# Two-layer network with Hyena convolution, attention and feed-forward blocks

A Trainium2 kernel in Tile, and a series of changes to it. Each change is traced through the code, then its result is given.

The kernel runs a Hyena layer and an attention layer, each with a feed-forward part, over 512 latent and 128 context tokens held as five blocks of 128. Large products go through `mm3`, which takes operands split into a high and a low F32R part and adds three matmuls in PSUM; `TokenPass.run` walks the contraction tiles, calls hooks between them and hands each finished block to `done`. In `attention`, two key/value passes and two query passes leave their blocks in `zb`, hooks normalise and transpose them, and a loop of 32 steps then computes scores and values. Working tiles come from tags with few slots, such as `small` (5), `act` (4) and `qkvb` (2). The framework derives the waits between engines from the tile accesses, and a slot passes on only when every access of its earlier tile is done.

## The inputs

The reference program's inputs, by name, type and shape:

~~~text
x_prompt: float32 [1, 128, 1024]
x_sample: float32 [1, 512, 1024]
cache_k: float32 [1, 1, 256, 2, 128]
cache_v: float32 [1, 1, 256, 2, 128]
c: float32 [1, 1024]
c_ctx: float32 [1024]
w_mod: float32 [2, 1024, 6144]
b_mod: float32 [2, 6144]
ln_g: float32 [2, 2, 1024]
ln_b: float32 [2, 2, 1024]
hy_in_w: float32 [1, 1024, 3072]
hy_in_b: float32 [1, 3072]
hy_short_w: float32 [1, 3, 3072]
hy_short_b: float32 [1, 3072]
hy_pos_w1: float32 [1, 33, 64]
hy_pos_b1: float32 [1, 64]
hy_pos_w2: float32 [1, 2, 64, 64]
hy_pos_b2: float32 [1, 2, 64]
hy_pos_wout: float32 [1, 64, 2048]
hy_freq: float32 [1, 64]
hy_filt_bias: float32 [1, 1024]
hy_out_w: float32 [1, 1024, 1024]
hy_out_b: float32 [1, 1024]
at_qkv_w: float32 [1, 1024, 1536]
at_qkv_b: float32 [1, 1536]
at_q_gain: float32 [1, 128]
at_k_gain: float32 [1, 128]
at_o_w: float32 [1, 1024, 1024]
at_o_b: float32 [1, 1024]
ff_in_w: float32 [2, 1024, 5632]
ff_in_b: float32 [2, 5632]
ff_conv_w: float32 [2, 3, 5632]
ff_conv_b: float32 [2, 5632]
ff_out_w: float32 [2, 2816, 1024]
ff_out_b: float32 [2, 1024]
~~~

## The kernel

This version passes the check below. Parts that the changes do not touch are left out, as marked.

~~~python
import math
from contextlib import ExitStack
import numpy as np
import concourse.bacc as bacc
import concourse.bass as bass
import concourse.tile as tile
from concourse import bass_utils, mybir
from concourse.masks import make_identity
F32 = mybir.dt.float32
F32R = mybir.dt.float32r
I32 = mybir.dt.int32
AF = mybir.ActivationFunctionType
ALU = mybir.AluOpType
AX = mybir.AxisListType
P = 128
D = 1024
KD = D // P
L = 512
LC = 128
NT = L + LC
FF = 2816
KF = FF // P
WC = 644
WO = 642
C0 = 514
ALPHA = 4.0 ** 0.25
SCALE = 128.0 ** -0.5
TWO_PI = 2.0 * math.pi
MAGIC = 1.5 * 2.0 ** 23
TURN = float(np.nextafter(np.float32(TWO_PI), np.float32(0.0)))
LAT3 = (0, 1, 2)
REST = (3, 4)
ALL5 = (0, 1, 2, 3, 4)
def shape_constants():
# ... lines 35 to 61 left out
    def blocks(m):
        return m.reshape(m.shape[0], 2, P, 256).transpose(2, 0, 1, 3).astype(f4)
# ... lines 64 to 68 left out
    cols = np.tile(np.arange(64), L // 64).astype(f4)
# ... lines 70 to 77 left out
COLS = {}
def laid_out(x):
    def col(a):
        return a.reshape(-1, P).T
    def dup(a):
        return np.concatenate([a, a]).reshape(P, 1)
# ... lines 84 to 124 left out
class Parts:
    def __init__(self, pool, name, kt, m, n, offs, spare=None):
        self.spare = spare
        self.pool, self.name, self.m, self.n, self.offs = pool, name, m, n, offs
        self.tiles = [pool.tile([P, m, n], F32, tag=f"{name}{i}", name=f"{name}{i}") for i in range(kt // m)]
    def at(self, k):
        return self.tiles[k // self.m][:, k % self.m]
    def four(self, g):
        return self.tiles[g]
    def part(self, k, m, toks):
        lo = self.offs[toks[0]]
        n = self.offs[toks[-1]] + P - lo
        return self.tiles[k // self.m][:, k % self.m:k % self.m + m, lo:lo + n], n
    def views(self, th, tl, toks):
        lo = self.offs[toks[0]]
        return {i: (th[:, self.offs[i] - lo:self.offs[i] - lo + P], tl[:, self.offs[i] - lo:self.offs[i] - lo + P]) for i in toks}
    def rest(self, b, k):
        src, n = self.part(k, 2, REST)
        c = k // self.m
        if k % self.m == 0:
            tag = f"{self.name}{c - 1}" if c else f"{self.name}s"
            self.split = (self.spare[0] if self.spare is not None and not c else self.pool).tile([P, 2, self.m, n], F32R, tag=tag, name=f"{self.name}r{c}")
# ... lines 147 to 150 left out
class Keep:
    def __init__(self, h, groups, acts):
        self.h, self.groups, self.acts = h, groups, acts
    def whl(self, g, wk, n):
        if g not in self.groups:
            return None
        s = self.groups.index(g)
        return [t().rearrange("p k t -> p (k t)")[:, s * 1024:(s + 1) * 1024].rearrange("p (m n) -> p m n", m=wk)
                for t in (lambda: self.h()[2], lambda: self.h()[3])]
    def act(self, k):
        if k not in self.acts:
            return None
        s = self.acts.index(k)
        return [self.h()[i][:, s:s + 1] for i in (0, 1)]
class TokenPass:
# ... lines 166 to 195 left out
    def begin(self):
        p = self.before
        kept = p.keep.groups if p.keep else []
        self.ws = {g: p.ws[g] for g in p.ring + kept}
        gs = p.ring + [g for g in range((self.kt + self.wk - 1) // self.wk) if g not in self.ws] + kept
        self.order = [k for g in gs for k in range(g * self.wk, min((g + 1) * self.wk, self.kt))]
    def prep(self, j):
        if self.order is None:
            self.begin()
        while self.next <= min(j, self.kt - 1):
# ... lines 206 to 213 left out
            while self.rest and (self.due + self.lag <= k or self.next == self.kt) and self.due < self.kt:
                self.rests.update(self.rest(self.due))
                self.due += 2
    def run(self, done, hooks, follow=None, early=None):
        b, kt, nn = self.b, self.kt, self.nn
        ahead = self.ahead
        outs = {(i, n): b.ps1() for i in self.toks for n in range(nn)}
        def product(j, i):
            k = self.order[j]
            (wh, wl), parts = self.parts[k]
            ah, al = parts[i]
            for n in range(nn):
                cs = slice(n * 512, (n + 1) * 512)
                b.mm3(outs[i, n], ah, al, wh[:, k % self.wk, cs], wl[:, k % self.wk, cs], j == 0, j == kt - 1)
        for j in range(kt - self.tail):
            self.prep(j + ahead)
            if follow and j + ahead >= kt:
                follow.prep(j + ahead - kt)
            for f in hooks.get(j, ()):
                f()
            for i in self.toks:
                product(j, i)
        self.prep(kt - 1)
        if follow:
            follow.prep(1)
        if early:
            early()
        for t, i in enumerate(self.toks):
            for f in hooks.get(f"t{t}", ()):
                f()
            for j in range(kt - self.tail, kt):
                product(j, i)
            done(i, [outs[i, n] for n in range(nn)])
class Build:
    def __init__(self, ctx, tc, io):
        self.ctx, self.tc, self.nc, self.io = ctx, tc, tc.nc, io
        self.n = 0
        self.cst = self.pool(ctx, "cst")
        self.wp = self.pool(ctx, "wp")
        self.sp = self.pool(ctx, "sp")
        self.open_psum()
        self.dram = ctx.enter_context(tc.tile_pool(name="dram", bufs=1, space=bass.MemoryType.DRAM))
    def uid(self, s):
        self.n += 1
        return f"{s}_{self.n}"
    def pool(self, stack, name, side=None, bufs=1, space=None):
        kw = {"space": space} if space else {}
        return stack.enter_context(self.tc.tile_pool(name=name, bufs=bufs, side=side, reuse_waits="tile", **kw))
    def open_psum(self):
        self.psum_stack = ExitStack()
        self.p1 = self.pool(self.psum_stack, "p1", bufs=8, space=bass.MemoryType.PSUM)
    def ps1(self):
        return self.p1.tile([P, 512], F32, tag="p1", name=self.uid("p1"))
    def raw(self, shape):
        return self.wp.tile(shape, F32, tag="raw", name=self.uid("raw"), bufs=3)
    def whl(self, shape):
        return self.wp.tile(shape, F32R, tag="whl", name=self.uid("whl"), bufs=6)
    def small(self, shape, dt=F32):
        return self.sp.tile(shape, dt, tag="small", name=self.uid("small"), bufs=5)
    def act_tile(self, shape, dt=F32R):
        return self.sp.tile(shape, dt, tag="act", name=self.uid("act"), bufs=4)
    def tiny(self, shape, tag):
        return self.cst.tile(shape, F32, tag=tag, name=self.uid(tag), bufs=1 if shape[1] > 4 else 2)
    def split(self, full, hi, lo, lo_eng=None):
        self.nc.scalar.copy(out=hi, in_=full)
        (lo_eng or self.nc.vector).tensor_tensor(out=lo, in0=full, in1=hi.bitcast(F32), op=ALU.subtract)
    def mm3(self, out, sh, sl, mh, ml, start, stop):
        mm = self.nc.tensor.matmul
        mm(out, lhsT=sh, rhs=mh, start=start, stop=False)
        mm(out, lhsT=sh, rhs=ml, start=False, stop=False)
        mm(out, lhsT=sl, rhs=mh, start=False, stop=stop)
    def vec(self, name):
        a, b = COLS[name]
        return self.cols[:, a:b]
    def setup(self):
        nc, io, cst = self.nc, self.io, self.cst
        self.cols = cst.tile([P, io["cols"].shape[1]], F32, name="cols")
        nc.sync.dma_start(out=self.cols, in_=io["cols"])
        self.ident = cst.tile([P, P], F32, name="ident")
        make_identity(nc, self.ident)
        self.condT = cst.tile([P, KD, 32], F32, name="condT")
        nc.gpsimd.memset(self.condT, 0.0)
        a = COLS["c"][0]
        nc.scalar.activation(self.condT[:, :, 0:2], self.cols[:, a:a + 16].rearrange("p (i k) -> p k i", i=2), AF.Silu)
        for l in range(2):
            t = self.vec(f"bm{l}")
            nc.gpsimd.tensor_scalar_add(t[:, 8:24], t[:, 8:24], 1.0)
            nc.gpsimd.tensor_scalar_add(t[:, 32:48], t[:, 32:48], 1.0)
        self.turns = cst.tile([P, 1], F32, name="turns")
        nc.vector.tensor_scalar_mul(self.turns, self.vec("freq"), 1.0 / TWO_PI)
        self.modsT = [cst.tile([P, 2, 48], F32, name=f"modsT{l}") for l in range(2)]
        self.zs = []
        for i in range(3):
            t = self.sp.tile([P, WC], F32, name=f"zs{i}")
            nc.gpsimd.memset(t[:, 0:1], 0.0)
            nc.gpsimd.memset(t[:, 513:515], 0.0)
            nc.gpsimd.memset(t[:, 643:644], 0.0)
            self.zs.append(t)
        self.nz = 0
        self.stores = []
    def ln_g(self, l, j):
        return self.vec("ln_g")[:, (2 * l + j) * 8:(2 * l + j + 1) * 8]
    def ln_b(self, l, j):
        return self.vec("ln_b")[:, (2 * l + j) * 8:(2 * l + j + 1) * 8]
    def out_b(self, l, j):
        return self.vec("fob")[:, 8 * l:8 * l + 8] if j else self.vec("aob" if l else "hob")
    def mod(self, l, i, chunk):
        return self.modsT[l][:, i, chunk * 8:(chunk + 1) * 8]
    def mods_units(self, l, rounds, apart=True):
        nc = self.nc
        for r in rounds:
            ps = None
            for k in range(KD):
                if ps is None:
                    ps = self.ps1()
                raw = self.raw([P, 2048])
                nc.sync.dma_start(out=raw, in_=self.io["w_mod"][l, k * P:(k + 1) * P, r * 2048:(r + 1) * 2048])
                for j in range(4):
                    nc.tensor.matmul(ps[32 * j:32 * j + 32, :], lhsT=self.condT[:, k, :],
                                     rhs=raw[:, j * 512:(j + 1) * 512], start=(k == 0), stop=(k == KD - 1),
                                     skip_group_check=True, tile_position=(0, 32 * j))
                if k == KD - 1:
                    sb = self.small([P, 512])
                    nc.scalar.copy(out=sb, in_=ps)
                    if apart:
                        yield
                    pt = self.ps1()
                    for q in range(4):
                        nc.tensor.transpose(out=pt[:, q * P:(q + 1) * P], in_=sb[:, q * P:(q + 1) * P], identity=self.ident)
                    v = pt.rearrange("p (q j i) -> p i j q", q=4, i=32)
                    for i in range(2):
                        nc.vector.tensor_tensor(
                            out=self.modsT[l][:, i, r * 16:(r + 1) * 16].rearrange("p (j q) -> p j q", q=4),
                            in0=v[:, i], in1=self.vec(f"bm{l}")[:, r * 16:(r + 1) * 16].rearrange("p (j q) -> p j q", q=4),
                            op=ALU.add)
                yield
    def to_dram_rows(self, vecs, n, name):
# ... lines 351 to 355 left out
        d = self.dram.tile([n, D], F32, name=name)
        nc.sync.dma_start(out=d.rearrange("n (k p) -> (n k) p", p=P), in_=sb)
        return d
    def derive(self, l):
        nc = self.nc
        v = self.cst.tile([P, 9, 8], F32, tag="derv", name=f"derv{l}", bufs=1)
        tmp = self.cst.tile([P, 8], F32, tag="dtmp", name=f"dtmp{l}", bufs=1)
# ... lines 363 to 376 left out
    def derive_next(self):
        nc = self.nc
        v = self.cst.tile([P, 3, 8], F32, name="dervn")
        tmp = self.cst.tile([P, 8], F32, tag="dtmp", name="dtmpn", bufs=1)
# ... lines 381 to 387 left out
    def h_scalars(self, g, b, l, shift, scale, name):
        nc = self.nc
        a = self.cst.tile([P, 2, 8], F32, name=name + "a")
        s = self.cst.tile([P, 2, 8], F32, name=name + "b")
# ... lines 392 to 396 left out
    def bcast(self, pool, dram_row, bufs=3):
        t = pool.tile([P, D], F32, tag="bc", name=self.uid("bc"), bufs=bufs)
        self.nc.sync.dma_start(out=t, in_=dram_row.broadcast_to([P, D]))
        return t
    def open_h(self, stack, ffn=None):
        hp = self.pool(stack, self.uid("hp"), side="right")
        if ffn is not None:
            self.fv = hp.tile([P, 220], F32, name=f"fv{ffn}")
            self.nc.sync.dma_start(out=self.fv, in_=self.io["fv"][ffn])
        return tuple(hp.tile([P, KD, n], F32R, name=self.uid(s)) for s, n in (("hhA", 384), ("hlA", 384), ("hhB", 256), ("hlB", 256)))
    def h_part(self, h, i):
        if i < 3:
            return h[0], h[1], slice(i * P, (i + 1) * P)
        return h[2], h[3], slice((i - 3) * P, (i - 2) * P)
# ... lines 411 to 466 left out
    def fm_load(self, w):
        raw = self.raw([P, KD, 256])
        self.nc.sync.dma_start(out=raw, in_=w)
        return raw
# ... lines 471 to 483 left out
    def fm_chunk(self, ws, hh, hl, n):
        ps = self.ps1()
        for k in range(KD):
            self.mm3(ps[:, :n], *ws[k], hh[:, k], hl[:, k], k == 0, k == KD - 1)
        return ps
    def fm_tile(self, raw, half, h):
        ws = self.fm_weights(raw, half)
        return self.fm_chunk(ws, h[0], h[1], 384), self.fm_chunk(ws, h[2], h[3], 256)
    def fm_tiles(self, parts, h, pending, ws=None):
        a = []
        ws = ws or [self.fm_weights(*p) for p in parts]
        for j, w in enumerate(ws):
            a.append(self.fm_chunk(w, h[0], h[1], 384))
            if j and pending:
                pending.pop(0)()
        return [(x, self.fm_chunk(w, h[2], h[3], 256)) for x, w in zip(a, ws)]
# ... lines 500 to 513 left out
    def tm_pass(self, act, kt, w, nn, toks, lo_eng, before=None, **kw):
        return TokenPass(self, act, kt, w, nn, toks, lo_eng, before, **kw)
    def act_split(self, full):
        def act(k, m, toks, th=None, tl=None):
            src, n = full.part(k, m, toks)
            if th is None:
                th, tl = self.act_tile([P, m, n]), self.act_tile([P, m, n])
            self.split(src, th, tl)
            return [full.views(th[:, j], tl[:, j], toks) for j in range(m)]
        return act, lambda k: full.rest(self, k)
# ... lines 524 to 533 left out
    def out_projection(self, passes, xs, gates, finish, hooks=None, final=None, early=None, mid=None, after=None, at=None):
        nc, whole = self.nc, len(passes) == 2
        def done(i, ps, n0=0, between=None):
            g = gates()[1 if i == 4 else 0]
            ts = []
# ... lines 539 to 545 left out
            for t, cs in ts:
                nc.vector.tensor_tensor(out=xs[i][:, cs], in0=xs[i][:, cs], in1=t, op=ALU.add)
        def last(i, ps):
            done(i, ps, 0 if whole else 1, mid if i == 4 else None)
            if final:
                final(i, *self.layer_stats([xs[i]]), 0)
            else:
                self.layer_norms([xs[i]], True)
# ... lines 554 to 561 left out
        return [lambda i=i: finish(i, xs[i]) for i in REST]
    def carry(self, xs, d, eng, tile, single=False):
        for r, op, part in ((0, ALU.mult, xs), (1, ALU.add, xs[:4]), (2, ALU.add, xs[4:])):
            t = tile([P, D])
            self.nc.sync.dma_start(out=t, in_=d[r:r + 1, :].broadcast_to([P, D]))
            for x in part:
                eng.tensor_tensor(out=x, in0=x, in1=t, op=op)
                if single:
                    yield
            if not single:
                yield
    def sin_layer(self, parts, rhs, b):
        nc = self.nc
        n = len(parts) * 320
        u = self.small([P, n])
        for i, w in enumerate(parts):
            ps = self.ps1()
            nc.tensor.matmul(ps[:, 0:320], lhsT=w, rhs=rhs, start=True, stop=True)
            nc.vector.tensor_scalar(out=u[:, 320 * i:320 * i + 320], in0=ps[:, 0:320], scalar1=b, scalar2=self.turns,
                                    op0=ALU.add, op1=ALU.mult)
        t = self.small([P, n])
        nc.vector.tensor_scalar(out=t, in0=u, scalar1=MAGIC, scalar2=-MAGIC, op0=ALU.add, op1=ALU.add)
        nc.vector.tensor_tensor(out=u, in0=u, in1=t, op=ALU.subtract)
        out = self.small([P, n])
        nc.scalar.activation(out, u, AF.Sin, scale=TURN)
        return out
    def filter_mlp(self, fp):
# ... lines 589 to 595 left out
        hs = fp.tile([P, NT], F32R, name="hs")
        nc.scalar.copy(out=t[64:128, :], in_=h[64:128, :])
        nc.vector.tensor_copy(out=hs[0:64, :], in_=h[0:64, :])
        nc.vector.tensor_tensor(out=hs[64:128, :], in0=h[64:128, :], in1=t[64:128, :].bitcast(F32), op=ALU.subtract)
        self.hs = hs
    def filter_consts(self, fp):
        nc, io = self.nc, self.io
        self.fch = fp.tile([P, 4, 2, 256], F32R, name="fch")
        self.fcl = fp.tile([P, 4, 2, 256], F32R, name="fcl")
        t = self.raw([P, 4, 2, 256])
        nc.sync.dma_start(out=t, in_=io["k_flt"])
        for m in range(4):
            self.split(t[:, m], self.fch[:, m], self.fcl[:, m], nc.gpsimd)
        self.fcd = fp.tile([P, 2, P], F32, name="fcd")
        nc.sync.dma_start(out=self.fcd, in_=io["k_cdft"][:, 0:2])
    def filter_weights(self, fp, g):
        nc, io = self.nc, self.io
        raw = fp.tile([P, 2, 256], F32, tag="wor", name=f"wor{g}", bufs=2)
        nc.sync.dma_start(out=raw, in_=io["wout"][:, g])
        dec = fp.tile([P, 5, 256], F32, tag="dec", name=f"dec{g}", bufs=2)
        nc.sync.dma_start(out=dec, in_=io["k_decay"][:, g])
        fb = fp.tile([1, 256], F32, tag="fb", name=f"fb{g}", bufs=2)
        nc.sync.dma_start(out=fb, in_=io["filt_bias"][:, g * 256:(g + 1) * 256])
        sd = self.act_tile([P, 2, 256], F32)
        nc.gpsimd.tensor_tensor(out=sd[:, 0], in0=raw[:, 0], in1=raw[:, 1], op=ALU.add)
        nc.gpsimd.tensor_tensor(out=sd[:, 1], in0=raw[:, 1], in1=raw[:, 0], op=ALU.subtract)
        sh = fp.tile([P, 512], F32R, tag="wsh", name=f"wsh{g}", bufs=1)
        sl = fp.tile([P, 512], F32R, tag="wsl", name=f"wsl{g}", bufs=1)
        self.split(sd.rearrange("p a c -> p (a c)"), sh, sl, nc.gpsimd)
        return sh, sl, dec, fb
    def filter_taps(self, fp, g, ws):
        nc = self.nc
        sh, sl, dec, fb = ws
        th, tl, tctx = [], [], None
        for t in (0, 1, 2, 3, 4):
            ps = self.ps1()
            lhs = self.hs[:, t * P:(t + 1) * P]
            nc.tensor.matmul(ps, lhsT=lhs, rhs=sh, start=True, stop=False)
            nc.tensor.matmul(ps, lhsT=lhs, rhs=sl, start=False, stop=True)
            kt = fp.tile([P, 2, 256], F32, tag="ktc" if t == 4 else "kt", name=f"kt{g}_{t}", bufs=2 if t == 4 else 3)
            nc.vector.tensor_tensor(out=kt, in0=ps.rearrange("p (a c) -> p a c", a=2),
                                    in1=dec[:, t:t + 1].broadcast_to([P, 2, 256]), op=ALU.mult)
            if t in (0, 4):
                z = fp.tile([1, 256], F32, tag="z0", name=f"z0_{g}_{t}", bufs=1)
                nc.vector.tensor_tensor(out=z, in0=kt[0:1, 0], in1=kt[0:1, 1], op=ALU.subtract)
                nc.vector.scalar_tensor_tensor(out=kt[0:1, 0], in0=z, scalar=0.5, in1=fb, op0=ALU.mult, op1=ALU.add)
            if t == 4:
                tctx = kt
            else:
                a = fp.tile([P, 2, 256], F32R, tag=f"kth{t}", name=f"kth{g}_{t}", bufs=2)
                b = fp.tile([P, 2, 256], F32R, tag=f"ktl{t}", name=f"ktl{g}_{t}", bufs=2)
                self.split(kt, a, b, nc.gpsimd if t % 2 else None)
                th.append(a)
                tl.append(b)
        return th, tl, tctx
    def store(self):
        for dst, src in self.stores:
            self.nc.sync.dma_start(out=dst, in_=src)
        self.stores = []
    def filter_spectrum(self, fp, g, kst, taps):
# ... lines 656 to 658 left out
        d = self.dram.tile([P, 5, 512], F32, name=f"Kd{g}")
        kst[g] = d
        def piece(j):
            return self.act_tile([P, 512], F32)
        for part in range(2):
# ... lines 664 to 673 left out
            nc.scalar.copy(out=ta, in_=pa)
            for j, op in ((2 * part, ALU.add), (2 * part + 1, ALU.subtract)):
                k = piece(j)
                nc.vector.tensor_tensor(out=k, in0=ta, in1=pb, op=op)
                self.stores.append((d[:, j], k))
            if part == 0:
                yield
                self.store()
        pc = self.ps1()
        for part in range(2):
            nc.tensor.matmul(pc[:, part * 256:(part + 1) * 256], lhsT=self.fcd[:, part], rhs=tctx[:, part], start=True, stop=True)
        k = piece(4)
        nc.scalar.copy(out=k, in_=pc)
        self.stores.append((d[:, 4], k))
    def first_h(self, h):
        nc = self.nc
        a, b = self.modsT[0][:, :, 8:16], self.modsT[0][:, :, 0:8]
        for k0 in range(0, KD, 3):
            m = min(3, KD - k0)
            raw = self.raw([P, m, NT])
            nc.sync.dma_start(out=raw, in_=self.io["xt"][:, k0:k0 + m])
# ... lines 695 to 717 left out
    def hyena(self, h, xy, fill, kst, hy, ready, before, xs):
# ... lines 719 to 723 left out
        for d in range(2):
            ch = hy.tile([P, 2, 2, 256], F32R, name=f"dfth{d}")
            cl = hy.tile([P, 2, 2, 256], F32R, name=f"dftl{d}")
# ... lines 727 to 729 left out
        cd = hy.tile([P, 4, P], F32, name="cdft")
        nc.sync.dma_start(out=cd, in_=io["k_cdft"])
        (fh, fl), (ih, il) = cons
        def tile_of(part, g, half):
            if (part, g) not in raws:
                raws[part, g] = self.fm_load(io["hy_in"][4 * part + g])
            return raws[part, g], half
        def conv(part, g, half, ps=None):
            if ps is None:
                ps = self.fm_tile(*tile_of(part, g, half), h)
            next(fill, None)
            return self.conv_tile(ps, self.vec("hv"), part * 8 + 2 * g + half, 24)
        class Group:
            pass
        def begin(g):
            q = Group()
            q.eo, q.uc = {}, {}
            q.K = hy.tile([P, 5, 512], F32, tag="K", name=f"Kr{g}")
            nc.sync.dma_start(out=q.K, in_=kst[g])
            return q
        def gated(q, half, t1, tv):
# ... lines 751 to 753 left out
            uc = hy.tile([P, P], F32, tag="uc", name=self.uid("uc"), bufs=2)
            nc.vector.tensor_tensor(out=uc, in0=t1[:, C0:WO], in1=tv[:, C0:WO], op=ALU.mult)
            eo = hy.tile([P, 2, 256], F32, tag="eo", name=self.uid("eo"), bufs=2)
# ... lines 757 to 759 left out
        def turn(q, half):
# ... lines 761 to 770 left out
            eh = hy.tile([P, 4, 256], F32R, tag="eh", name=self.uid("eh"))
            el = hy.tile([P, 4, 256], F32R, tag="el", name=self.uid("el"))
            ec = hy.tile([P, 256], F32, tag="ec", name=self.uid("ec"))
# ... lines 774 to 777 left out
        def spectrum(g, q):
            eh, el, ec = q.e
            K = q.K
            zh = hy.tile([P, 4, 2, 256], F32R, tag="zh", name=self.uid("zh"))
            zl = hy.tile([P, 4, 2, 256], F32R, tag="zl", name=self.uid("zl"))
            def dft(out, m, b0):
                for f in range(2):
                    fs = slice(f * P, (f + 1) * P)
                    for t in range(2):
                        self.mm3(out[:, f * 256:(f + 1) * 256], fh[:, m, t, fs], fl[:, m, t, fs],
                                 eh[:, b0 + t], el[:, b0 + t], t == 0, t == 1)
            def product(o, ka, a, kb, b, op):
                m1 = self.small([P, 512])
                m2 = self.small([P, 512])
                nc.vector.tensor_tensor(out=m1, in0=a, in1=K[:, ka], op=ALU.mult)
                nc.vector.tensor_tensor(out=m2, in0=b, in1=K[:, kb], op=ALU.mult)
                nc.vector.tensor_tensor(out=m1, in0=m1, in1=m2, op=op)
                self.split(m1, zh[:, o].rearrange("p f c -> p (f c)"), zl[:, o].rearrange("p f c -> p (f c)"))
# ... lines 796 to 808 left out
            yc = hy.tile([P, 2, 256], F32, tag="yc", name=self.uid("yc"))
# ... lines 810 to 819 left out
        def inverse(g, z, x0s):
            zh, zl, yc = z
            for half in range(2):
# ... lines 823 to 833 left out
                T = self.act_tile([P, 256], F32)
# ... lines 835 to 880 left out
    def ffn_first(self, l, part):
        w, v = self.io["ff_in"][l], self.nc.vector
        if part == 0:
            rg, rv = self.fm_load(w[0]), self.fm_load(w[11])
            self.first = [[(rg, 0), (rv, 0), (rg, 1), (rv, 1)], []]
        parts, ws = self.first
        for j in ((0,), (1, 2), (3,))[part]:
            ws.append(self.fm_weights(*parts[j], j == 0, v))
    def ffn_in(self, l, h, hid, fill, pending, late, ready, ahead):
        nc = self.nc
        w = self.io["ff_in"][l]
# ... lines 892 to 914 left out
    def qkv_pass(self, h, c, toks, before=None):
        def act(k, m, toks):
            r = {}
            for i in toks:
                hh, hl, cs = self.h_part(h, i)
                r[i] = (hh[:, k, cs], hl[:, k, cs])
            return [r]
        return self.tm_pass(act, KD, self.io["qkv"][c], 1, toks, self.nc.vector, before, tail=4)
    def attention(self, h, hstack, ap, oT, outs, pending, first, xs):
        nc, io, tc = self.nc, self.io, self.tc
        kTh = ap.tile([P, 2, 768], F32R, name="kTh")
        kTl = ap.tile([P, 2, 768], F32R, name="kTl")
        vh = ap.tile([P, 6, 256], F32R, name="vh")
        vl = ap.tile([P, 6, 256], F32R, name="vl")
        qT = oT
        kc = ap.tile([P, 2, P], F32, name="kc")
        vc = ap.tile([P, 256], F32, name="vc")
        st = ExitStack()
        rp2 = ap
        rp = self.pool(st, "rope")
        gains, tabs, qb = [], [], {}
        def bias(c0):
            qb[c0] = rp.tile([P, 512], F32, tag="qkvb", name=f"qkvb{c0}", bufs=2)
            nc.sync.dma_start(out=qb[c0], in_=io["qkv_b"][:, c0:c0 + 512].broadcast_to([P, 512]))
        def prepare():
            bias(1024)
            bias(0)
            cs, sn = self.act_tile([P, 4, P], F32), self.act_tile([P, 4, P], F32)
            nc.sync.dma_start(out=cs, in_=io["k_rope"][:, 0])
            nc.sync.dma_start(out=sn, in_=io["k_rope"][:, 1])
            g = rp.tile([P, 2, P], F32, name="gains")
            gs = self.act_tile([P, 2, P], F32)
            for t, j in ((g, 0), (gs, 1)):
                nc.sync.dma_start(out=t.rearrange("p a d -> p (a d)"), in_=io["gains"][j:j + 1].broadcast_to([P, 2 * P]))
            yield
            for t, nm in enumerate(("k", "q")):
                ta = rp.tile([P, 4, P], F32, name=f"{nm}ta")
                tb = rp.tile([P, 4, P], F32, name=f"{nm}tb")
                nc.gpsimd.tensor_tensor(out=ta, in0=cs, in1=g[:, t:t + 1].broadcast_to([P, 4, P]), op=ALU.mult)
                nc.gpsimd.tensor_tensor(out=tb, in0=sn, in1=gs[:, t:t + 1].broadcast_to([P, 4, P]), op=ALU.mult)
                gains.append(g[:, t:t + 1])
                tabs.append((ta, tb))
                yield
        def caches():
            cv = self.small([P, 2, 256])
            nc.sync.dma_start(out=cv, in_=io["cv"])
            self.split(cv, vh[:, 4:6], vl[:, 4:6])
            ck = self.small([P, 2, 256])
            nc.sync.dma_start(out=ck, in_=io["ck"])
            self.split(ck, kTh[:, :, 512:768], kTl[:, :, 512:768])
        zb = {}
        def biased(c0, nh, toks):
            def done(i, ps):
                z = self.small([P, 4, P])
                nc.vector.tensor_tensor(out=z.rearrange("p h d -> p (h d)"), in0=ps[0], in1=qb[c0], op=ALU.add)
                zb[c0, i] = z
                squares(c0, nh, toks, i)
                if nh == 4 and i:
                    q_norm(c0 // 512, i - 1)
            return done
        scales = {}
        def scratch(c0, nh):
            if c0 == 512:
                t = rp.tile([P, 512], F32, tag="qkvb", name=self.uid("qkvb"), bufs=2)
                return t.rearrange("p (h d) -> p h d", h=nh)
            return self.act_tile([P, nh, P], F32)
        sums = {}
        def squares(c0, nh, toks, i):
            if c0 not in sums:
                sums[c0] = self.tiny([P, nh * len(toks)], f"ss{nh * len(toks)}")
            t = toks.index(i)
            sq = scratch(c0, nh)
            for j in range(nh):
                nc.scalar.activation(sq[:, j], zb[c0, i][:, j], AF.Square, accum_out=sums[c0][:, t * nh + j:t * nh + j + 1])
        def rms(c0, nh, toks):
            n = nh * len(toks)
            ss = sums.pop(c0)
            nc.vector.tensor_scalar_mul(ss, ss, 1.0 / P)
            rs = self.tiny([P, n, 1], f"rq{n}")
            self.rstd(ss, rs.rearrange("p h o -> p (h o)"), n, 1)
            if nh == 4:
                ng = rp2.tile([P, n], F32, name=f"ng{c0}")
                ps = rp2.tile([P, n], F32, name=f"ps{c0}")
                rs = rs.rearrange("p h o -> p (h o)")
                nc.vector.tensor_scalar_mul(ng, rs, -SCALE)
                nc.vector.tensor_scalar_mul(ps, rs, SCALE)
                for t, i in enumerate(toks):
                    scales[c0, i] = ng[:, t * nh:(t + 1) * nh], ps[:, t * nh:(t + 1) * nh]
                return
            for t, i in enumerate(toks):
                scales[c0, i] = rs[:, t * nh:(t + 1) * nh]
        def normed(z, nh, i, isk, rs, c0):
            if rs is not None:
                nc.vector.tensor_tensor(out=z, in0=z, in1=rs.broadcast_to([P, nh, P]), op=ALU.mult)
            if i == 4:
                nc.vector.tensor_tensor(out=z, in0=z, in1=gains[isk].broadcast_to([P, nh, P]), op=ALU.mult)
                return
            ta, tb = tabs[isk]
            sq = scratch(c0, nh)
            nc.gpsimd.tensor_tensor(out=sq.rearrange("p h (d t) -> p h d t", t=2),
                                    in0=z.rearrange("p h (d t) -> p h d t", t=2)[:, :, :, ::-1],
                                    in1=tb[:, i:i + 1].broadcast_to([P, nh, P]).rearrange("p h (d t) -> p h d t", t=2),
                                    op=ALU.mult)
            nc.vector.tensor_tensor(out=z, in0=z, in1=ta[:, i:i + 1].broadcast_to([P, nh, P]), op=ALU.mult)
            nc.vector.tensor_tensor(out=z, in0=z, in1=sq, op=ALU.add)
        def turn_heads(z, nh):
            ps = self.ps1()
            for j in range(nh):
                nc.tensor.transpose(out=ps[:, j * P:(j + 1) * P], in_=z[:, j], identity=self.ident)
            return ps[:, 0:nh * P].rearrange("p (h t) -> p h t", h=nh)
        def kv_norm(i):
            z = zb[1024, i]
            vv = z[:, 2:4].rearrange("p h d -> p (h d)")
# ... lines 1028 to 1030 left out
            else:
                self.split(vv, vh[:, i], vl[:, i])
            normed(z[:, 0:2], 2, i, 0, scales[1024, i], 1024)
            if i == 4:
                nc.sync.dma_start(out=outs[2], in_=z[:, 0:2].rearrange("p h d -> p (h d)"))
        def kv_turn(i):
            v = turn_heads(zb.pop((1024, i)), 2)
            if i == 4:
                nc.scalar.copy(out=kc, in_=v)
            else:
                self.split(v, kTh[:, :, i * P:(i + 1) * P], kTl[:, :, i * P:(i + 1) * P])
        def q_norm(n, i):
            normed(zb[n * 512, i], 4, i, 1, None, n * 512)
        def q_turn(n, i):
            v = turn_heads(zb.pop((n * 512, i)), 4)
            nc.scalar.copy(out=qT.four(n)[:, :, i * P:(i + 1) * P], in_=v)
        def plan(*items):
            d = {}
            for k, f, *a in items:
                d.setdefault(k, []).append(lambda f=f, a=a: f(*a))
            return d
        heads = {}
        def head_rows(hd):
            heads[hd] = [self.act_tile([P, 512]) for _ in range(2)]
            self.split(qT.at(hd)[:, 0:512], *heads[hd])
        def products(u, j, out):
            qs, ks = slice(u % 4 * P, (u % 4 + 1) * P), slice(j * 384, (j + 1) * 384)
            qh, ql = heads[u // 4]
            self.mm3(out, qh[:, qs], ql[:, qs], kTh[:, u // 16, ks], kTl[:, u // 16, ks], True, True)
        probs = {}
        def spare_rows(u):
            if u % 2 == 0:
                probs["raw"] = self.raw([P, 2, 2, 512])
            return probs["raw"][:, u % 2, :, 0:384]
        def row_scales(u):
            return [t[:, u // 4 % 4:u // 4 % 4 + 1] for t in scales[u // 16 * 512, u % 4]]
# ... lines 1067 to 1080 left out
        def normalise(u, pr, sm):
            nc.vector.reciprocal(out=sm, in_=sm)
            nc.gpsimd.tensor_scalar(out=pr, in0=pr, scalar1=sm, scalar2=0.0, op0=ALU.mult, op1=ALU.add)
            probs[u] = pr
        ps = [first, self.qkv_pass(h, 2, REST, first)] + [self.qkv_pass(h, c, ALL5) for c in (0, 1)]
        prep = prepare()
        carry = self.carry(xs, self.dn, nc.vector, lambda s: rp.tile(s, F32, tag="row", name=self.uid("row"), bufs=2), True)
        ps[0].run(biased(1024, 2, LAT3), plan((1, next, prep), (2, next, prep), (3, pending[0]), ("t0", pending[1]), ("t1", next, prep),
                                              ("t2", caches)), ps[1])
        ps[1].run(biased(1024, 2, REST), plan((0, rms, 1024, 2, LAT3), (0, kv_norm, 0), (1, kv_norm, 1), ("t0", kv_turn, 0),
                                              ("t0", kv_norm, 2), ("t1", kv_turn, 1)), ps[2])
        ps[2].run(biased(0, 4, ALL5), plan((0, rms, 1024, 2, REST), (0, kv_norm, 3), (1, kv_norm, 4), (1, kv_turn, 2), (2, next, carry),
                                           (3, next, carry), (3, next, carry), ("t0", kv_turn, 3), ("t0", next, carry), ("t1", kv_turn, 4),
                                           ("t1", next, carry)), ps[3])
        ps[3].run(biased(512, 4, ALL5), plan((0, bias, 512), (0, q_norm, 0, 4), (0, rms, 0, 4, ALL5), *[(i, q_turn, 0, i) for i in range(4)],
                                             *[(i, next, carry) for i in range(4)], ("t0", next, carry), ("t0", q_turn, 0, 4),
                                             *[(f"t{u + 2}", first_scores, u) for u in range(2)]))
        for _ in carry:
            pass
        q_norm(1, 4)
        hstack.close()
        self.psum_stack.close()
        with ExitStack() as st2:
            pp = self.pool(st2, "pp", side="right", bufs=2)
            sp2 = self.pool(st2, "sp2", bufs=2, space=bass.MemoryType.PSUM)
            self.p1 = self.pool(st2, "spt", bufs=4, space=bass.MemoryType.PSUM)
            def context_scores(grp):
                ps = self.ps1().rearrange("p (h t) -> p h t", h=4)
                pr = pp.tile([P, 4, P], F32, tag="pc", name=self.uid("pc"), bufs=1)
                mx, sm = self.tiny([P, 4], "mx4"), self.tiny([P, 4, 1], "sm4")
                for j in range(4):
                    nc.tensor.matmul(ps[:, j], lhsT=qT.at(4 * grp + j)[:, 512:640], rhs=kc[:, grp], start=True, stop=True)
                nc.vector.tensor_reduce(out=mx, in_=ps, axis=AX.X, op=ALU.max)
                ng, sc = scales[512 * grp, 4]
# ... lines 1115 to 1120 left out
            def context_turn(grp):
                ptc = pp.tile([P, 512], F32, tag="ptc", name=self.uid("ptc"), bufs=1)
                nc.scalar.copy(out=ptc.rearrange("p (h t) -> p h t", h=4), in_=turn_heads(zb["c", grp], 4))
                zb["t", grp] = ptc
            def context_values(grp):
                po = self.ps1()
                nc.tensor.matmul(po, lhsT=vc[:, grp * P:(grp + 1) * P], rhs=zb["t", grp], start=True, stop=True)
                nc.scalar.copy(out=oT.four(grp)[:, :, 512:640], in_=po.rearrange("p (h t) -> p h t", h=4))
            def scores(u):
                if u % 4 == 0 and u // 4 not in heads:
                    head_rows(u // 4)
                s = sp2.tile([P, 2, 512], F32, tag="s", name=self.uid("s"))
                for j in range(2):
                    products(u, j, s[:, j, 0:384])
                pr = spare_rows(u) if u < 12 else pp.tile([P, 2, 384], F32, tag="pr", name=self.uid("pr"), bufs=4)
# ... lines 1136 to 1141 left out
            def turned(u, pr, ph, pl):
                for b in range(2):
# ... lines 1144 to 1147 left out
                    cs = slice((u % 2) * P, (u % 2 + 1) * P)
                    self.split(v, ph[:, 3 * b:3 * b + 3, cs], pl[:, 3 * b:3 * b + 3, cs])
            def values(u, ph, pl):
                hd, qh = u // 4, (u % 4) // 2
                vs = slice((hd // 4) * P, (hd // 4 + 1) * P)
                po = self.ps1()
                for j in range(6):
                    self.mm3(po[:, 0:256], vh[:, j, vs], vl[:, j, vs], ph[:, j], pl[:, j], j == 0, j == 5)
                nc.scalar.copy(out=oT.at(hd)[:, qh * 256:(qh + 1) * 256], in_=po[:, 0:256])
            extra = plan((3, rms, 512, 4, ALL5), *[(2 * i + 1, q_turn, 1, i) for i in range(5)], (10, st.close),
                         *[(9 + 8 * g + d, f, g) for g in range(2) for d, f in ((0, context_scores), (2, context_turn), (3, context_values))])
            late = None
            for u in range(32):
                if u + 2 < 32:
                    scores(u + 2)
                for f in extra.get(u, ()):
                    f()
                if u % 2 == 0:
                    ph = pp.tile([P, 6, 256], F32R, tag="ph", name=self.uid("ph"))
                    pl = pp.tile([P, 6, 256], F32R, tag="pl", name=self.uid("pl"))
# ... lines 1168 to 1175 left out
    def run(self, outs):
        nc, tc, io = self.nc, self.tc, self.io
        self.setup()
        hstack, xyst, hyst = (ExitStack() for _ in range(3))
        h = self.open_h(hstack)
        kst = {}
        with ExitStack() as st:
            fp = self.pool(st, "fp")
            self.fz = self.act_tile([P, 320], F32)
            self.fm = self.act_tile([P, 4, P], F32)
            nc.sync.dma_start(out=self.fz, in_=io["k_zpos"])
            nc.sync.dma_start(out=self.fm, in_=io["fmat"])
            m0 = self.mods_units(0, (0,), False)
            mlp = self.filter_mlp(fp)
            next(mlp)
            ws = self.filter_weights(fp, 0)
            next(mlp)
            next(m0)
            self.filter_consts(fp)
            next(mlp, None)
            next(m0)
            taps = self.filter_taps(fp, 0, ws)
            ws, rounds = {}, {0: (2, 1, 1, 0), 1: (1, 0, 1, 0)}
            def at(g, spot):
                if (g, spot) in ((0, 0), (1, 0), (1, 3)):
                    w = len(ws) + 1
                    ws[w] = self.filter_weights(fp, w)
                for _ in range(rounds.get(g, (0,) * 4)[spot]):
                    next(m0, None)
                if (g, spot) == (2, 2):
                    self.first_h(h)
# ... lines 1207 to 1219 left out
        xs = [xp.tile([P, D], F32, name=f"x{i}") for i in range(4)]
# ... lines 1221 to 1228 left out
        xs.append(self.pool(self.ctx, "xp4", side="right").tile([P, D], F32, name="x4"))
        hstack, bst = ExitStack(), ExitStack()
        def open_ln(dram, row, fields, ffn=None):
            env["bc"] = self.pool(bst, self.uid("bc"))
            env["gates"] = [self.bcast(env["bc"], dram[row + i:row + i + 1, :], 2 if fields else 3) for i in range(2)]
            if fields:
                env["h"] = self.open_h(hstack, ffn)
                env["a"], env["b"] = self.h_scalars(*fields)
        def finish(i, x):
            self.make_h(x, i, env["h"], env["a"], env["b"])
# ... lines 1239 to 1252 left out
        for l in range(2):
# ... lines 1254 to 1264 left out
                def qkv(j):
                    if not env["qkv"]:
                        env["qkv"].append(self.qkv_pass(env["h"], 2, LAT3))
                    env["qkv"][0].prep(j)
                pending = self.out_projection(passes, xs, lambda: env["gates"], finish, None, None,
                                              *[lambda j=j: qkv(j) for j in (1, 3, 5)])
            else:
# ... lines 1272 to 1274 left out
                y2 = env["bc"].tile([P, D], F32, name="lnb")
# ... lines 1276 to 1301 left out
_OUTS = [(LC, D), (L, D), (LC, 256), (LC, 256)]
def kernel(**inputs):
# ... lines 1304 to 1307 left out
    io = {n[3:]: nc.dram_tensor(n, a.shape, mybir.dt.from_np(a.dtype), kind="ExternalInput").ap() for n, a in arrays.items()}
    outs = [nc.dram_tensor(f"out_{i}", s, F32, kind="ExternalOutput").ap() for i, s in enumerate(_OUTS)]
# ... lines 1310 to 1316 left out
~~~

## The check

Each version is built for the chip and then run in the instruction-level simulator with its race detector on. The run must end, and the outputs must be finite and agree with the reference within bounds. A version can fail by a data race (a PSUM bank conflict among them), a semaphore race, a deadlock, NaN or inf, wrong values, a read of memory that it has not written, or a refusal by the build. The simulator fills memory that was never written with NaN and refuses most reads of bytes that still belong to an earlier tile. Tile gives a tile its slot at its first write; tiles of one tag take their slots in the order in which the code first writes them, while other ready work may be reordered; a deadlock over slots is found when the kernel is built.

## Change 1, to the kernel above

~~~diff
--- before.py
+++ after.py
@@ -968,6 +968,8 @@
                 z = self.small([P, 4, P])
                 nc.vector.tensor_tensor(out=z.rearrange("p h d -> p (h d)"), in0=ps[0], in1=qb[c0], op=ALU.add)
                 zb[c0, i] = z
+                if c0 == 512 and i > 1:
+                    return
                 squares(c0, nh, toks, i)
                 if nh == 4 and i:
                     q_norm(c0 // 512, i - 1)
~~~

In biased, done now returns after storing zb[512, i] for token blocks above 1 in the second query pass, skipping the squares and q_norm calls there. Two things are to be checked: whether every column of sums[512] is written before rms(512, 4, ALL5) reads it, and whether each zb[512, i] has been through q_norm before q_turn(1, i) transposes it.

`squares` makes `sums[512]` with `self.tiny([P, nh * len(toks)], f"ss{nh * len(toks)}")`, which is 4 × 5 = 20 columns. `tiny` gives it `bufs=1`, because 20 is above 4, and the first query pass used the same tag for `sums[0]`. `done` runs for blocks 0 to 4. Blocks 0 and 1 reach `squares` and write columns 0 to 7; blocks 2, 3 and 4 return, so columns 8 to 19 have no writer.

At step 3, `rms` runs `nc.vector.tensor_scalar_mul(ss, ss, 1.0 / P)` over all 20 columns. Twelve of them still hold bytes of `sums[0]`, the earlier tile of that single slot, so the simulator refuses the read. A chip would compute these queries' scales from the values that the first query pass left there.

The second place is broken too. `done` calls only `q_norm(1, 0)`, and `q_norm(1, 4)` follows later, so blocks 1, 2 and 3 are transposed without being normed. Those `zb` tiles are written memory, so that fault would show only in the outputs; the read in `rms` is met first.

Verdict: it reads memory that it has not written, or goes out of bounds.

Result: the version read memory that it had not written, or went out of bounds.

~~~text
RuntimeError: Attempt to read data for sbuf tensor ss20_1148_8889 (id: 1002) accessed memory that's potentially conflicting with
  - ss20_1110_8632 (line 276, 
~~~

## Change 2, to the kernel above

~~~diff
--- before.py
+++ after.py
@@ -282,6 +282,14 @@
         mm(out, lhsT=sh, rhs=mh, start=start, stop=False)
         mm(out, lhsT=sh, rhs=ml, start=False, stop=False)
         mm(out, lhsT=sl, rhs=mh, start=False, stop=stop)
+    def queued(self, f, *engines):
+        done = self.nc.cur_bb.bb.instructions
+        with ExitStack() as st:
+            for e in engines or (mybir.EngineType.DVE,):
+                last = next((i for i in reversed(done) if i.engine == e), None)
+                if last is not None:
+                    st.enter_context(self.tc.issue_after(last))
+            return f()
     def vec(self, name):
         a, b = COLS[name]
         return self.cols[:, a:b]
@@ -968,6 +976,8 @@
                 z = self.small([P, 4, P])
                 nc.vector.tensor_tensor(out=z.rearrange("p h d -> p (h d)"), in0=ps[0], in1=qb[c0], op=ALU.add)
                 zb[c0, i] = z
+                if c0 == 512 and i > 1:
+                    return
                 squares(c0, nh, toks, i)
                 if nh == 4 and i:
                     q_norm(c0 // 512, i - 1)
@@ -1041,6 +1051,11 @@
                 self.split(v, kTh[:, :, i * P:(i + 1) * P], kTl[:, :, i * P:(i + 1) * P])
         def q_norm(n, i):
             normed(zb[n * 512, i], 4, i, 1, None, n * 512)
+        def q_late(i):
+            self.queued(lambda: (squares(512, 4, ALL5, i), q_norm(1, i)), mybir.EngineType.DVE, mybir.EngineType.Activation, mybir.EngineType.Pool)
+        def carried(n):
+            for _ in range(n):
+                self.queued(lambda: next(carry, None))
         def q_turn(n, i):
             v = turn_heads(zb.pop((n * 512, i)), 4)
             nc.scalar.copy(out=qT.four(n)[:, :, i * P:(i + 1) * P], in_=v)
@@ -1097,7 +1112,7 @@
                                              *[(f"t{u + 2}", first_scores, u) for u in range(2)]))
         for _ in carry:
             pass
-        q_norm(1, 4)
+        q_norm(1, 1)
         hstack.close()
         self.psum_stack.close()
         with ExitStack() as st2:
@@ -1154,7 +1169,8 @@
                 for j in range(6):
                     self.mm3(po[:, 0:256], vh[:, j, vs], vl[:, j, vs], ph[:, j], pl[:, j], j == 0, j == 5)
                 nc.scalar.copy(out=oT.at(hd)[:, qh * 256:(qh + 1) * 256], in_=po[:, 0:256])
-            extra = plan((3, rms, 512, 4, ALL5), *[(2 * i + 1, q_turn, 1, i) for i in range(5)], (10, st.close),
+            extra = plan((9, rms, 512, 4, ALL5), *[(2 * i, q_late, i) for i in range(2, 5)], *[(2 * i + 1, q_turn, 1, i) for i in range(5)],
+                         (10, st.close),
                          *[(9 + 8 * g + d, f, g) for g in range(2) for d, f in ((0, context_scores), (2, context_turn), (3, context_values))])
             late = None
             for u in range(32):
~~~

For query blocks 2 to 4 of the second pass, squares and q_norm move into the score loop through q_late and queued, and rms moves to step 9. Two things are to be checked: whether every zb[512, i] is squared, then normed, before rms and q_turn use the results, and whether the issue_after edges and the qkvb slots in rp admit an order that completes.

Blocks 0 and 1 still reach `squares` in `done`, writing columns 0 to 7 of the 20. `done` for block 1 calls `q_norm(1, 0)`, and `q_norm(1, 1)` follows the carry loop. `q_late` runs for blocks 2, 3 and 4 at steps 4, 6 and 8. Its tuple is evaluated left to right, so `squares` fills columns 8 to 19 from the raw block before `q_norm` rewrites it. `rms` at step 9 finds 20 columns, and `q_turn` at steps 1, 3, 5, 7 and 9 follows each norm. `row_scales` needs `scales[512, ...]` only from unit 16, whose `scores` call stands at step 14.

Each `issue_after` edge leads from an instruction already traced to a later one on the same engine. `qb[512]` holds one of two `qkvb` slots through block 4's add; scratch tiles use the other in turn, each fully accessed before the code writes the next. The last is written at step 8, ahead of `(10, st.close)`. `q_late` takes no `small` slot. Edges, data and slot waits all point forward in the traced order, so that order completes.

Verdict: it passes the check.

Result: the version passed the check.

## Change 3, on top of change 2

~~~diff
--- before.py
+++ after.py
@@ -1100,15 +1100,12 @@
         ps = [first, self.qkv_pass(h, 2, REST, first)] + [self.qkv_pass(h, c, ALL5) for c in (0, 1)]
         prep = prepare()
         carry = self.carry(xs, self.dn, nc.vector, lambda s: rp.tile(s, F32, tag="row", name=self.uid("row"), bufs=2), True)
-        ps[0].run(biased(1024, 2, LAT3), plan((1, next, prep), (2, next, prep), (3, pending[0]), ("t0", pending[1]), ("t1", next, prep),
-                                              ("t2", caches)), ps[1])
-        ps[1].run(biased(1024, 2, REST), plan((0, rms, 1024, 2, LAT3), (0, kv_norm, 0), (1, kv_norm, 1), ("t0", kv_turn, 0),
-                                              ("t0", kv_norm, 2), ("t1", kv_turn, 1)), ps[2])
-        ps[2].run(biased(0, 4, ALL5), plan((0, rms, 1024, 2, REST), (0, kv_norm, 3), (1, kv_norm, 4), (1, kv_turn, 2), (2, next, carry),
-                                           (3, next, carry), (3, next, carry), ("t0", kv_turn, 3), ("t0", next, carry), ("t1", kv_turn, 4),
-                                           ("t1", next, carry)), ps[3])
+        ps[0].run(biased(1024, 2, LAT3), plan((1, next, prep), (2, next, prep), (3, pending[0]), ("t0", pending[1]), ("t1", next, prep)), ps[1])
+        ps[1].run(biased(1024, 2, REST), plan((0, rms, 1024, 2, LAT3), (1, kv_norm, 0), (2, kv_norm, 1), (3, kv_norm, 2), ("t1", kv_turn, 0)), ps[2])
+        ps[2].run(biased(0, 4, ALL5), plan((0, kv_turn, 1), (0, rms, 1024, 2, REST), (1, kv_turn, 2), (1, kv_norm, 3), (2, kv_norm, 4),
+                                           (3, caches), ("t0", kv_turn, 3), ("t1", kv_turn, 4)), ps[3])
         ps[3].run(biased(512, 4, ALL5), plan((0, bias, 512), (0, q_norm, 0, 4), (0, rms, 0, 4, ALL5), *[(i, q_turn, 0, i) for i in range(4)],
-                                             *[(i, next, carry) for i in range(4)], ("t0", next, carry), ("t0", q_turn, 0, 4),
+                                             *[(i, carried, n) for i, n in ((0, 2), (1, 3), (2, 3), (3, 2))], ("t0", q_turn, 0, 4),
                                              *[(f"t{u + 2}", first_scores, u) for u in range(2)]))
         for _ in carry:
             pass
~~~

The change moves caches into the first query pass, respaces the kv_norm and kv_turn hooks, and issues all planned carry steps in the second query pass through carried. Two things are to be checked: whether the small tiles of caches get slots while zb[1024, i] tiles are live, and whether the edges from carried leave an order in which the row slots are released.

`small` has 5 slots. The first pass leaves three `zb[1024, i]` tiles and block 3 makes four; `("t1", kv_turn, 0)` drops one before block 4 adds its own. In `ps[2]`, `kv_turn` of blocks 1 and 2 at steps 0 and 1 leaves two, so `cv` and `ck` at step 3 bring the count to four. Each is freed by its own `split`. Those splits write `vh[:, 4:6]` and `kTh[:, :, 512:768]` with their low halves, apart from blocks 0 to 3, and the score hooks begin only at `t2` of `ps[3]`. Every `kv_norm` stands after its `rms` and before its `kv_turn`.

`carry` with `single` yields 5 + 4 + 1 = 10 times, and `carried` takes 2 + 3 + 3 + 2 = 10. With two `row` slots, the third row's load at step 3 needs the first row's slot, whose five multiplies are traced at steps 0 and 1. The edges bind only VectorE instructions, each behind one traced earlier, while the row loads issue from `nc.sync`. No multiply waits on a later load, so the slot is released and the order completes.

Verdict: it passes the check.

Result: the version passed the check.
